# Forward pass through convolution, sparse-attention, differential-attention and feed-forward blocks

A Trainium2 kernel in Tile, and a series of changes to it. Each change is traced through the code, then its result is given.

The residual `x` stays in SBUF as eight 128-row blocks of 256 tokens, and the phases in `PHASES` update it one after another. `Stream` loads weight chunks by DMA into four `raw` slots and splits most of them into F32R `hi` and `lo` tiles, from which three matmuls per product rebuild near-fp32 precision in PSUM banks. `step` interleaves matmul quanta with the splitting of the next two split chunks and with the pending post-processing of the previous step, mostly on the Vector and Scalar engines. Tracked reads and writes of tiles order the engines. Each tag has a fixed number of slots, and a slot returns only after the last access to its tile.

## The kernel

This version passes the check below. Parts that the changes do not touch are left out, as marked.

~~~python
import math
from contextlib import ExitStack
import numpy as np
import concourse.bass as bass
import concourse.tile as tile
from concourse import mybir
from concourse._compat import with_exitstack
F32 = mybir.dt.float32
F32R = mybir.dt.float32r
I32 = mybir.dt.int32
AF = mybir.ActivationFunctionType
ALU = mybir.AluOpType
AX = mybir.AxisListType
T = 256
D = 1024
KD = D // 128
DFF = 2816
NFF = DFF // 128
EPS = 1e-6
NEG = -1e30
CLAMP = -1e29
WIN = (2, 4, 8, 16)
NCMP = 15
CB = 32
NSLOPE = [2.0 ** (-8.0 * i / 16) for i in range(1, 17)]
DSLOPE = [2.0 ** (-8.0 * i / 8) for i in range(1, 9)]
LAM_INIT = 0.8 - 0.6 * math.exp(-0.3)
RING_RAW, RING_HI, RING_LO = 4, 3, 3
CW = 2048
NKM = 6
GAP_WIN = 2
KMAN = 0
DTAIL = ((0, 2), (1, 2), (2, 2), (3, 2), (0, 3), (1, 3), (2, 3), (3, 3))
DPREP = (7, 11, 13)
DORD = (("dqk", 0), ("dv", 0), ("dqk", 1), ("dqk", 2), ("dqk", 3), ("dv", 1))
DNORM = ((0, 1, 2, 4, 5),) * 4
DSEQ = ("S0", "M0", "S1", "X0", "M1", "G0", "X1", "T0", "G1", "T1", "V0", "V1", "N1", "N2", "N3", "O")
DAT = ((14, 14, 15, 15, 15, 16, 16, 17, 17, 18, 18, 19, 20, 21, 22, 23),
       (30, 30, 31, 31, 31, 32, 32, 33, 33, 34, 34, 35, 36, 37, 38, 39),
       (38, 38, 39, 39, 39, 40, 40, 41, 41, 42, 48, 48, 49, 50, 51, 52),
       (46, 46, 47, 47, 47, 48, 48, 49, 49, 50, 52, 52, 53, 54, 55, 56))
ET = mybir.EngineType
MAN = {ET.PE, ET.DVE, ET.Activation}
ADA_AT = {("win", 6): [(0, 8, 1)], ("win", 7): [(0, 9, 1)], ("win", 8): [(0, 10, 1)], ("win", 9): [(0, 11, 1)],
          ("win", 10): [(1, 0, 1)], ("wout", 0): [(1, 1, 0)], ("wout", 1): [(1, 2, 0)], ("wout", 2): [(1, 3, 0)],
          ("gap", 0): [(1, 4, 1), (1, 5, 1), (1, 6, 1), (1, 7, 1)]}
ADA_PE = [(l, j) for v in ADA_AT.values() for l, j, pe in v if pe]
URG = 300
RS_A, RS_B, RS_C = 0.3755206278511626, -3.334403276049452, 4.9973733441164345
# ... lines 50 to 53 left out
    def add(self, name, n):
        self.cols[name] = (self.n, n)
        self.n += n
CL = Layout()
for _n, _w in (("ident", 128), ("ones", 128), ("nbias", 384),
               ("cbias", 30), ("valid", 2), ("invalid", 2), ("corr", 64), ("nsl", 32), ("nsl4", 32), ("invs", 16), ("invd", 32)):
    CL.add(_n, _w)
PL = Layout()
# ... lines 62 to 65 left out
NC0, NP0 = 256, 88
def weave(prep, post):
    hi, lo = prep
    n, m = len(lo), len(post)
# ... lines 70 to 79 left out
class Stream:
    def __init__(self, nc, pool):
# ... lines 82 to 85 left out
        self.npd = 0
    def add(self, ap, cols, split=True):
        self.src.append((ap, cols, split))
        self.raw.append(None)
        self.hl.append(None)
        self.done.append(False)
        return len(self.src) - 1
    def pump(self):
        while self.nd < len(self.src) and (self.nd < RING_RAW or self.done[self.nd - RING_RAW]):
            i = self.nd
            ap, cols, _ = self.src[i]
            t = self.pool.tile([128, CW], F32, tag="raw", name=f"raw{i}", bufs=RING_RAW)
# ... lines 98 to 102 left out
    def finish(self, i):
        self.done[i] = True
        self.pump()
    def ahead(self, i, n):
        while n and i + 1 < len(self.src):
            i += 1
            n -= self.src[i][2]
        return i
    def prep(self, upto):
        nc = self.nc
        hi, lo = [], []
        while self.npd <= min(upto, len(self.src) - 1):
# ... lines 115 to 119 left out
            def alloc(i=i):
                h = self.pool.tile([128, CW], F32R, tag="hi", name=f"hi{i}", bufs=RING_HI)
                l = self.pool.tile([128, CW], F32R, tag="lo", name=f"lo{i}", bufs=RING_LO)
# ... lines 123 to 125 left out
            for p in range(npiece):
                def fh(i=i, p=p, w=w, alloc=alloc):
# ... lines 128 to 130 left out
                    nc.scalar.copy(self.hl[i][0][:, sl], self.raw[i][:, sl])
                def fl(i=i, p=p, w=w, last=(p == npiece - 1)):
                    h, l = self.hl[i]
                    sl = slice(p * w, (p + 1) * w)
# ... lines 135 to 140 left out
PHASES = ("first", 0, "nsa", 1, 2, "diff", 3)
@with_exitstack
def body(ctx: ExitStack, tc, d, out, phases=PHASES):
    nc = tc.nc
    V, A, PE = nc.vector, nc.scalar, nc.tensor
    sb = ctx.enter_context(tc.tile_pool(name="sb", bufs=1))
    ps = ctx.enter_context(tc.tile_pool(name="ps", bufs=1, space=bass.MemoryType.PSUM))
    st = Stream(nc, sb)
    def mm(o, lhsT, rhs, start, stop):
        PE.matmul(o, lhsT, rhs, start=start, stop=stop, skip_group_check=True)
    def mm3(o, wh, wl, ah, al, start, stop):
        mm(o, wh, ah, start, False)
        mm(o, wh, al, False, False)
        mm(o, wl, ah, False, stop)
    def t512(name, dt=F32):
        return sb.tile([128, 512], dt, tag="t512", name=name, bufs=8)
    def t256(name):
        return sb.tile([128, 256], F32, tag="t256", name=name, bufs=4)
    def tiny(name, n):
        return sb.tile([128, 64], F32, tag="tiny", name=name, bufs=12)[:, :n]
    def pmm(name):
        return ps.tile([128, 512], F32, tag="mm", name=name, bufs=4)
    def p_s(name):
        return ps.tile([128, 512], F32, tag="s", name=name, bufs=2)
    def p_pt(name):
        return ps.tile([128, 512], F32, tag="pt", name=name, bufs=1)
    def p_o(name):
        return ps.tile([128, 512], F32, tag="o", name=name, bufs=1)
    cst = sb.tile([128, CL.n], F32, name="cst")
    par = sb.tile([128, PL.n], F32, name="par")
    x = sb.tile([128, KD, T], F32, name="x")
    xh = sb.tile([128, KD, T], F32R, name="xh")
    xl = sb.tile([128, KD, T], F32R, name="xl")
    S2 = sb.tile([128, 512], F32, name="S2")
    rB = sb.tile([128, T], F32, name="rB")
    def C(name):
        o, n = CL.cols[name]
        return cst[:, o:o + n]
    def P(name):
        o, n = PL.cols[name]
        return par[:, o:o + n]
    regA = sb.tile([128, NFF * T], F32, tag="regA", name="regA0")
    cact = regA[:, 0:1024]
    wpool = regA[:, 1024:2048]
    Y = regA[:, 2048:4096]
    scr = regA[:, 4096:5120]
    regB = sb.tile([128, NFF * T], F32R, tag="regB", name="regB0")
# ... lines 188 to 195 left out
    sid = {}
    def add(key, ap, cols, split=True):
        sid[key] = st.add(ap, cols, split)
    def add_first():
# ... lines 200 to 215 left out
        for j in range(4):
            add(("wout", 1, j), d["wout"][1, j], 2048)
    def add_ffn(n):
        for j in range(NFF):
            add(("fin", n, j), d["fin"][n, j], 2048)
        for j in range(4):
            for q, (k0, k1) in enumerate(FK):
                add(("fout", n, j, q), d["fout"][n, j, :, k0 * 256:k1 * 256], (k1 - k0) * 256)
    FK = ((0, 8), (8, 15), (15, 22))
    def add_nsa():
        for nm in ("kc", "vc"):
            add((nm,), d["n_" + nm], 2048)
        for nm in ("nk", "w1", "nq0", "w1b", "nv", "gt", "nq1"):
            if nm[:2] == "w1":
                o = 2 * (nm == "w1b")
                for i in range(o, o + 2):
                    add(("w1", i), d["n_w1"][i], 2048, False)
            elif nm == "gt":
                add(("gt",), d["n_gt"], 8 * 128)
            else:
                for i in range(2):
                    add((nm, i), d[nm][i], 2048)
        for i in range(4):
            add(("no", i), d["n_out"][i], 2048)
    def add_diff():
        for nm, g in DORD:
            for i in range(2):
# ... lines 243 to 246 left out
        for i in range(4):
            add(("do", i), d["d_out"][i], 2048)
    adds = {"first": add_first, "nsa": add_nsa, "diff": add_diff}
    for ph in phases:
        add_ffn(ph) if ph in range(4) else adds[ph]()
# ... lines 252 to 255 left out
    LA = 2
    def run(quanta, pre=(), bg=()):
        for f in pre:
            f()
        n, m, e = len(quanta), len(bg), 0
        for i, q in enumerate(quanta):
            q()
            while e < (i + 1) * m // n:
                bg[e]()
                e += 1
        while e < m:
            bg[e]()
            e += 1
    def urgent(f):
        def g():
            with tc.high_priority(URG):
                f()
        return g
    def in_order(on):
# ... lines 275 to 277 left out
        elif state.get("man"):
            state.pop("man").__exit__(None, None, None)
    def step(key, quanta, post, pre=(), extra_bg=(), keep=False):
        i = sid[key] if key is not None else None
        preps = st.prep(st.ahead(i, LA)) if i is not None else ([], [])
        pend = list(state["pend"])
        extra_bg = [urgent(f) for f in extra_bg]
        run(quanta, pre, weave(preps, pend + list(extra_bg)))
        state["pend"] = list(post)
    def pair_quanta(pt, key, ah, al, ks, koff=0, first=True, last=True, order="j", per=4):
        seq = []
        if order == "j":
# ... lines 290 to 294 left out
            def f(a=a):
                h, l = st.hl[sid[key]]
                for n in range(a, min(a + per, len(seq))):
                    j, k = seq[n]
                    w = slice(k * 256 + j * 128, k * 256 + (j + 1) * 128)
                    if order == "j":
                        s_ = first and k == ks[0]
                    else:
                        s_ = first and n == 0
                    mm3(pt[:, j * 256:(j + 1) * 256], h[:, w], l[:, w], ah(k + koff), al(k + koff),
                        s_, last and k == ks[-1])
            out.append(f)
        return out
    X_H = lambda k: xh[:, k, :]
    X_L = lambda k: xl[:, k, :]
    def rsqrt(y, v, scratch):
        a, b = scratch
        V.tensor_scalar(y.bitcast(I32), v.bitcast(I32), -0.5, float(0x5F3759DF), op0=ALU.mult, op1=ALU.add)
# ... lines 313 to 319 left out
    tok = {}
    def stats(halves, given=None):
        cell = {"p": given}
        def a():
            p = p_s("ssq")
            n = 0
            for t_ in range(2):
                for hf in range(halves):
                    mm(p[:, t_:t_ + 1], S2[:, hf * 256 + t_ * 128:hf * 256 + (t_ + 1) * 128], C("ones")[:, 0:1],
                       n == 0, True)
                    n += 1
            cell["p"] = p
# ... lines 332 to 345 left out
        return [a, b, c]
    def post_x(j, g):
        def a():
            for k in (2 * j, 2 * j + 1):
                A.activation(xh[:, k, :], x[:, k, :], AF.Copy, scale=g[:, k:k + 1])
        def b():
            for k in (2 * j, 2 * j + 1):
                V.scalar_tensor_tensor(xl[:, k, :], x[:, k, :], g[:, k:k + 1], xh[:, k, :].bitcast(F32),
                                       op0=ALU.mult, op1=ALU.subtract)
        return [a, b] + squares(j)
# ... lines 356 to 369 left out
    def first():
        mod = sb.tile([128, 2, 24], F32, name="mod")
        G1 = sb.tile([128, 2, 8], F32, name="G1")
        SH = sb.tile([128, 2, 8], F32, name="SH")
        GP = sb.tile([128, 2, 8], F32, name="GP")
# ... lines 375 to 394 left out
        def ada(l, j):
            def part(i):
                def f():
                    r = st.raw[sid["ada", l, j]]
                    V.tensor_tensor_reduce(out=scr, in0=r[:, i * 1024:(i + 1) * 1024], in1=cact, scale=1.0, scalar=0.0,
                                           op0=ALU.mult, op1=ALU.add, accum_out=mod[:, l, 2 * j + i:2 * j + i + 1])
                    if i == 1:
                        st.finish(sid["ada", l, j])
                        ada_fin(l, j, mod[:, l, 2 * j:2 * j + 2])
                return f
# ... lines 405 to 407 left out
            def f():
                c["t"] = t256("hx")
                V.scalar_tensor_tensor(c["t"], x[:, k, :], G1[:, l, k:k + 1], rB, op0=ALU.mult, op1=ALU.mult)
                A.activation(xh[:, k, :], c["t"], AF.Identity, bias=SH[:, l, k:k + 1])
# ... lines 412 to 415 left out
        pp = [sb.tile([128, 384], F32, name=f"pp{i}", tag="P", bufs=5)[:, 0:16 + T] for i in range(2)]
        zp = sb.tile([128, 384], F32, name="zp", tag="P", bufs=5)[:, 0:2 + T]
# ... lines 418 to 458 left out
        def post_uc(pt, l, j):
            def a():
                u = t256("u")
                A.copy(u, pt[:, 0:256])
                V.tensor_tensor(zp[:, 2:], pt[:, 256:512], u, op=ALU.mult)
            def b():
                w = P("w_conv")[:, (l * 4 + j) * 3:(l * 4 + j) * 3 + 3]
                c1, c2, c3 = t256("c1"), t256("c2"), sb.tile([128, 384], F32, tag="PT", name="cv", bufs=3)[:, 0:256]
# ... lines 467 to 471 left out
        def post_bg(pt, l, j):
            def a():
                sg = t256("sga")
                A.activation(sg, pt[:, 256:512], AF.Silu)
                q = t256("cq")
                V.tensor_tensor(q, conv[j], sg, op=ALU.mult)
                y = t256("ya")
                V.tensor_tensor(y, pt[:, 0:256], q, op=ALU.mult)
                split_y(y, j)
            return [a]
        ycell = {}
        Yt = [Y[:, t_ * 1024:(t_ + 1) * 1024] for t_ in range(2)]
        def post_y(pv, half):
            def a():
                if half == 0:
                    ycell["ss"] = tiny("ssy", 4)
                for t_ in range(2):
                    q = 2 * half + t_
                    sq = t512("sq")
                    A.activation(sq, pv[t_], AF.Square, accum_out=ycell["ss"][:, q:q + 1])
                    if half == 0:
                        A.copy(Yt[t_][:, 0:512], pv[t_])
                    else:
                        V.tensor_copy(Yt[t_][:, 512:1024], pv[t_])
                if half == 0:
                    ycell["v"] = tiny("vy", 2)
                    V.tensor_scalar(ycell["v"], ycell["ss"][:, 0:2], 1.0 / D, EPS, op0=ALU.mult, op1=ALU.add)
            return [a]
        def norm_y():
            ss, v = ycell["ss"], ycell["v"]
            V.scalar_tensor_tensor(v, ss[:, 2:4], 1.0 / D, v, op0=ALU.mult, op1=ALU.add)
            y = tiny("ry", 2)
            rsqrt(y, v, (tiny("ya", 2), tiny("yb", 2)))
            dg = t256("dgy")
            for t_ in range(2):
                V.tensor_scalar(dg[:, t_ * 128:(t_ + 1) * 128], C("ident"), y[:, t_:t_ + 1], None, op0=ALU.mult)
            ycell["dg"] = dg
        def add_y(l, j):
            def a():
                p = pmm("yT")
                for k in (2 * j, 2 * j + 1):
                    for t_ in range(2):
                        o = (k % 2) * 256 + t_ * 128
                        mm(p[:, o:o + 128], Yt[t_][:, k * 128:(k + 1) * 128], ycell["dg"][:, t_ * 128:(t_ + 1) * 128],
                           True, True)
                for k in (2 * j, 2 * j + 1):
                    V.scalar_tensor_tensor(x[:, k, :], p[:, (k % 2) * 256:(k % 2 + 1) * 256], GP[:, l, k:k + 1], x[:, k, :],
                                           op0=ALU.mult, op1=ALU.add)
            return [a]
        def sq_pe(j):
            def a():
                sq = t512("sq")
                A.activation(sq, x[:, 2 * j:2 * j + 2, :].rearrange("p k t -> p (k t)"), AF.Square)
                if j == 0:
                    ycell["ssq"] = p_o("ssq")
                for i in range(2):
                    for t_ in range(2):
                        mm(ycell["ssq"][:, t_:t_ + 1], sq[:, i * 256 + t_ * 128:i * 256 + (t_ + 1) * 128], C("ones")[:, 0:1],
                           j == 0 and i == 0 and t_ == 0, j == 3 and i == 1)
            return [a]
        def y_quanta(pv, l, m):
            half, part = m % 2, 1 - m // 2
            seq = [(t_, i) for t_ in range(2) for i in range(4)]
# ... lines 535 to 538 left out
                def f(a0=a0):
                    h, lo = st.hl[sid["wout", l, m]]
                    for t_, i in seq[a0:a0 + 2]:
                        k = part * 4 + i
                        tsl = slice(k * 256 + t_ * 128, k * 256 + (t_ + 1) * 128)
                        w = slice(i * 512, (i + 1) * 512)
                        mm(pv[t_], yh[:, tsl], h[:, w], k == 4, False)
                        mm(pv[t_], yl[:, tsl], h[:, w], False, False)
                        mm(pv[t_], yh[:, tsl], lo[:, w], False, k == 3)
                out_.append(f)
            return out_
        def ada_pe(l, j, bank=p_s):
            cell = {}
            def f():
                r = st.raw[sid["ada", l, j]]
                p = cell["p"] = bank("ad")
                for k in range(8):
                    g = k % 3
                    mm(p[g * 32:(g + 1) * 32, 0:256], cst_c[:, k, :], r[:, k * 256:(k + 1) * 256], k < 3, k > 4)
                t_ = cell["t"] = t256("adr")
                A.copy(t_[0:96], p[0:96, 0:256])
                st.finish(sid["ada", l, j])
# ... lines 561 to 565 left out
            return [f, g]
        def ada_at(nm, j):
            fs = []
            for l, i, pe in ADA_AT.get((nm, j), ()):
                fs += ada_pe(l, i) if pe else ada(l, i)
            return fs
        cst_c = sb.tile([128, 8, 32], F32, name="cst_c")
# ... lines 573 to 589 left out
                def f(i=i):
                    h, l = st.hl[sid["wk", k]]
                    for j in range(2):
                        w = slice(i * 256 + j * 128, i * 256 + (j + 1) * 128)
                        mm3(kpt[i][:, j * 256:(j + 1) * 256], h[:, w], l[:, w], X_H(k), X_L(k), k == 0 and j == 0, k == 7)
# ... lines 595 to 602 left out
        for l in range(2):
# ... lines 604 to 619 left out
            for j in range(NKM if l == 0 else 0, 12):
                key = ("win", l, j)
                pt = pmm("win")
                ex = []
                if l == 0:
                    ex = [f for p_ in back[:2] for f in p_] + ada_at("win", j)
                    back = back[2:]
                elif 6 <= j < 10:
                    ex = ada(1, 2 + j)
                post = win_post(pt, j)
                step(key, pair_quanta(pt, key, X_H, X_L, range(8), order="k" if j == 0 else "j"), post, extra_bg=ex)
                in_order(False)
            pvs = [[pmm("y0"), pmm("y1")], [p_pt("y2"), p_o("y3")]]
            for m in range(4):
                ex = ada_at("wout", m) if l == 0 else []
                step(("wout", l, m), y_quanta(pvs[m % 2], l, m), post_y(pvs[0], 0) if m == 2 else [], extra_bg=ex)
            run([], state["pend"])
            state["pend"] = []
            in_order(True)
            run([], post_y(pvs[1], 1))
            norm_y()
            if l == 0:
                gap = [ada_pe(l_, i, pmm) for l_, i, _ in ADA_AT["gap", 0]]
                gap = [f for n in range(0, len(gap), 2) for q in zip(*gap[n:n + 2]) for f in q]
                run([], gap[:4])
                for j in range(4):
                    run([], add_y(l, j))
                for j in range(4):
                    run([], sq_pe(j))
                chain, bc = stats(0, ycell["ssq"])[1:]
                run([], [chain] + gap[4:6] + [bc] + gap[6:])
                hs = [make_h(1, k) for k in range(8)]
                hs = [hs[0][0]] + [f for k in range(7) for f in (hs[k + 1][0], hs[k][1])] + [hs[7][1]]
                run([], hs)
            else:
                for j in range(4):
                    run([], add_y(l, j) + post_x(j, P("ffn1")[:, 0:8]))
                state["pend"] = stats(2)
    def boundary():
        pend = state["pend"]
        cut = len(pend) - 3
        state["pend"] = []
        return pend[:cut], pend[cut:]
    def ffn(n, gnext, final=False):
        gh = sb.tile([128, NFF * T], F32R, tag="regA", name=f"gh{n}")
        gl = sb.tile([128, NFF * T], F32R, tag="regB", name=f"gl{n}")
        def post_in(pt, j):
            cell = {}
            def a():
                t_ = t512("ab")
                V.tensor_tensor(two(t_), two(pt), rb2(), op=ALU.mult)
                cell["t"] = t_
# ... lines 672 to 693 left out
        G_H = lambda k: gh[:, k * 256:(k + 1) * 256]
        G_L = lambda k: gl[:, k * 256:(k + 1) * 256]
        def post_out(pt, j):
            def a():
                xx = x[:, 2 * j:2 * j + 2, :].rearrange("p k t -> p (k t)")
                V.scalar_tensor_tensor(xx, pt, 0.5, xx, op0=ALU.mult, op1=ALU.add)
                if final:
                    nc.sync.dma_start(out[:, 2 * j:2 * j + 2], x[:, 2 * j:2 * j + 2, :])
# ... lines 702 to 716 left out
    def factors(ssq, n, mul, nm):
# ... lines 718 to 728 left out
        return f
    def tok_quanta(pv, key, half, ahead=False):
        seq = [(t_, i) for t_ in range(2) for i in range(4)]
        if ahead:
# ... lines 733 to 735 left out
            def f(a0=a0):
                h, l = st.hl[sid[key]]
                for t_, i in seq[a0:a0 + 2]:
                    k = half * 4 + i
                    tsl = slice(t_ * 128, (t_ + 1) * 128)
                    w = slice(i * 512, (i + 1) * 512)
                    mm(pv[t_], xh[:, k, tsl], h[:, w], k == 0, False)
                    mm(pv[t_], xl[:, k, tsl], h[:, w], False, False)
                    mm(pv[t_], xh[:, k, tsl], l[:, w], False, k == 7)
            out_.append(f)
        return out_
    def norm_tok(pv, mul, dst, nm):
        cell = {}
        def a():
            ss = tiny(nm + "s", 16).rearrange("p (t h) -> p t h", t=2)
            for t_ in range(2):
                sq = t512("hsq")
                A.activation(sq, pv[t_], AF.Square)
                V.tensor_reduce(ss[:, t_], sq.rearrange("p (h c) -> p h c", h=8), axis=AX.X, op=ALU.add)
            cell["ss"] = ss
# ... lines 756 to 765 left out
        def e(n):
            def f():
                p = p_pt(nm + "T")
                for j in range(2):
                    for t_ in range(2):
                        PE.transpose(p[:, j * 256 + t_ * 128:j * 256 + (t_ + 1) * 128],
                                     cell["qn"][t_][:, (2 * n + j) * 128:(2 * n + j + 1) * 128], C("ident"))
                dst[n](p)
            return f
        return [a, b, c, e(0), e(1)]
    def tr_unit(u, eng=None):
        def f():
            p = p_pt("PT")
            for i in range(3):
                PE.transpose(p[:, i * 128:(i + 1) * 128], u["s"][:, i * 128:(i + 1) * 128], C("ident"))
            s_ = sb.tile([128, 384], F32, tag="PT", name="PTs", bufs=3)
            A.copy(s_, p[:, 0:384])
            u["pt"] = s_
        return f
    def pipeline(units, lag_x=1, lag_t=2, lag_v=3):
        n = len(units)
        slots = []
        for s_ in range(n + lag_v):
            sl = []
            if s_ < n:
                sl += [units[s_]["S"], units[s_]["M"], units[s_]["X"]]
            if 0 <= s_ - lag_x < n:
                sl += [units[s_ - lag_x]["G"]]
            if 0 <= s_ - lag_t < n:
                sl += [units[s_ - lag_t]["T"]]
            if 0 <= s_ - lag_v < n:
                sl += [units[s_ - lag_v]["V"]]
            slots.append([f for f in sl if f is not None])
        return slots
    def post_res(pt, j, gnext):
        def a():
            xx = x[:, 2 * j:2 * j + 2, :].rearrange("p k t -> p (k t)")
            V.tensor_tensor(xx, pt, xx, op=ALU.add)
        return [a] + post_x(j, gnext)
    def out_proj(key, oh, ol, gnext, plan, rest):
        O_H = lambda k: oh[:, k * 256:(k + 1) * 256]
        O_L = lambda k: ol[:, k * 256:(k + 1) * 256]
        pts = [pmm(f"op{i}") for i in range(3)]
        pq = lambda i, ks, first, last, per=4: pair_quanta(pts[i], (key, i), O_H, O_L, ks, first=first, last=last,
                                                           order="k", per=per)
        pend = list(state["pend"])
        state["pend"] = []
        for n, (ks, bg) in enumerate(plan):
            qs = [q for i in range(3) for q in pq(i, ks, n == 0, False, 2)]
            if n == 0:
                run(qs, weave(st.prep(sid[key, 0] + 2), []), pend + [urgent(f) for f in bg])
            else:
                run(qs, (), [urgent(f) for f in bg])
        run(pq(0, rest, False, True))
        run(pq(1, rest, False, True), (), weave(st.prep(sid[key, 0] + 3), post_res(pts[0], 0, gnext)))
        run(pq(2, rest, False, True), (), post_res(pts[1], 1, gnext))
        state["pend"] = post_res(pts[2], 2, gnext)
        pt = pmm("op3")
        step((key, 3), pair_quanta(pt, (key, 3), O_H, O_L, range(8), order="j"), post_res(pt, 3, gnext))
        state["pend"] = state["pend"] + stats(2)
    def nsa():
        ra = sb.tile([128, NFF * T], F32, tag="regA", name="nsaA")
        rb = sb.tile([128, NFF * T], F32R, tag="regB", name="nsaB")
        oh, ol = rb[:, 0:2048], rb[:, 2048:4096]
        kwin = ra[:, 0:512].rearrange("p (i c) -> p i c", i=2)
        ksel = ra[:, 512:512 + 544].rearrange("p (i c) -> p i c", i=2)
# ... lines 832 to 836 left out
        qhat = [ra[:, 1056:1568]] + [sb.tile([128, 512], F32, tag="qhat", name=f"qhat{g}", bufs=3) for g in range(1, 4)]
        gq = sb.tile([128, 2], F32, name="gq")
        gk0 = sb.tile([128, 1], F32, name="gk0")
        pcp = [sb.tile([128, 256], F32, tag="pcp", name=f"pcp{i}", bufs=2) for i in range(2)]
        vct = sb.tile([128, 256], F32, name="vct")
# ... lines 842 to 850 left out
        def post_c(pt, pi):
            def a():
                rv = rB[:, None, :]
                lo = c2[pi][0:64].rearrange("p (a b) t -> p a b t", b=2)
                hi = c2[pi][64:128].rearrange("p (a b) t -> p a b t", b=2)
                V.tensor_tensor(lo[:, :, 0, 1:257], two(pt)[0:64], rv[0:64].to_broadcast([64, 2, T]), op=ALU.mult)
                V.tensor_tensor(hi[:, :, 1, 0:256], two(pt)[64:128], rv[64:128].to_broadcast([64, 2, T]), op=ALU.mult)
                nc.gpsimd.dma_start(hi[:, :, 0, 0:256], lo[:, :, 0, 1:257])
                nc.gpsimd.dma_start(lo[:, :, 1, 1:257], hi[:, :, 1, 0:256])
            return [a]
        def fill_kcp(half):
            def f():
                kp = []
# ... lines 864 to 874 left out
            return f
        def w1_q(half):
            out_ = []
            for a0 in range(0, 8, 2):
                def f(a0=a0):
                    if half == 0 and a0 == 0:
                        cell["hid"] = p_s("hid")
                    for i in (a0, a0 + 1):
                        for pi in range(2):
                            r = st.raw[sid["w1", 2 * half + pi]]
                            mm(cell["hid"][pi * 64:(pi + 1) * 64, 0:256], cell["kcp", half][pi][:, i * 60:i * 60 + 64],
                               r[:, i * 256:(i + 1) * 256], half == 0 and i == 0, half == 1 and i == 7)
                    if a0 == 6:
                        st.finish(sid["w1", 2 * half])
                        st.finish(sid["w1", 2 * half + 1])
# ... lines 890 to 908 left out
        def ktilde_a():
# ... lines 910 to 912 left out
            kk = sb.tile([128, 128], F32, tag="ge", name="kk", bufs=3)
            V.tensor_copy(kk[:, 0:60], p[:, 0:60])
            sq = sb.tile([128, 128], F32, tag="ge", name="ksq", bufs=3)
# ... lines 916 to 937 left out
        step(("vc",), pair_quanta(pt, ("vc",), X_H, X_L, range(8)), post_c(pt, 1) + [fill_kcp(0), fill_kcp(1)])
        def k_dst(b):
            def f(p):
                o = ksel[:, :, 16:272] if b == 0 else kwin
                A.activation(o, two(p), AF.Copy, scale=gq[:, b:b + 1])
            return f
        def q_dst(g):
            return lambda p: A.copy(qhat[g], p)
        def group(key, post, ahead=False, bg0=(), bg1=()):
            pv = [pmm(key + "0"), pmm(key + "1")]
            step((key, 0), tok_quanta(pv, (key, 0), 0, ahead), [], extra_bg=bg0)
            step((key, 1), tok_quanta(pv, (key, 1), 1), post(pv), extra_bg=bg1)
        def post_v(pv):
            def f():
                for t_ in range(2):
                    A.activation(vv[:, t_ * 512:(t_ + 1) * 512], pv[t_], AF.Copy, scale=tok["r"][:, t_:t_ + 1])
            return [f]
        group("nk", lambda pv: norm_tok(pv, None, [k_dst(0), k_dst(1)], "nk"))
        def gt_q():
            p = p_s("gt")
            h, l = st.hl[sid["gt",]]
            for k in range(8):
                w = slice(k * 128, (k + 1) * 128)
                mm3(p[:, 0:256], h[:, w], l[:, w], X_H(k), X_L(k), k == 0, k == 7)
            cell["gt"] = p
        def post_gt():
            g = t256("gt")
            V.tensor_tensor(g[0:48], cell["gt"][0:48, 0:256], rB[0:48], op=ALU.mult)
            cell["gs"] = g
        def post_gt2():
            p = p_s("gtT")
            for t_ in range(2):
                PE.transpose(p[:, t_ * 48:(t_ + 1) * 48], cell["gs"][0:48, t_ * 128:(t_ + 1) * 128],
                             C("ident")[0:48, 0:48])
            A.activation(gts, p[:, 0:96], AF.Tanh, scale=0.5)
            V.tensor_scalar(gts, gts, 0.5, 0.5, op0=ALU.mult, op1=ALU.add)
        step(("w1", 1), w1_q(0), [])
        group("nq0", lambda pv: norm_tok(pv, C("invs")[:, 0:8], [q_dst(0), q_dst(1)], "nq0"))
        step(("w1", 3), w1_q(1), [gelu, hid_t, ktilde_a, ktilde_b])
        group("nv", post_v)
        step(("gt",), [gt_q], [post_gt, post_gt2])
        obank = {}
        def gate_view(g, b):
            return gts.rearrange("p (t kv g b) -> p t kv g b", t=2, kv=4, g=4)[:, :, :, g, b]
        def cmp_units(g):
            u = {}
            def b(us):
                s_ = sb.tile([128, 128], F32, tag="ge", name="sc", bufs=3)[:, 0:120].rearrange(
# ... lines 986 to 1011 left out
            def c():
# ... lines 1013 to 1015 left out
                s_ = sb.tile([128, 384], F32, tag="PT", name="PCs", bufs=3)
# ... lines 1017 to 1022 left out
        def pair_unit(g, i, b, cmp_b):
            us = [{}, {}]
            slopes = [NSLOPE[(2 * i + n) * 4 + g] for n in range(2)]
            W = (slice(0, 128), slice(128, 384))
            c0 = 16 if b == 0 else 0
            WS = ((0, 128 + c0), (128 + c0, 384 + 2 * c0))
# ... lines 1029 to 1038 left out
            def M():
# ... lines 1040 to 1048 left out
                for n, u in enumerate(us):
                    u["s"] = sb.tile([128, 384], F32, tag="P", name="P", bufs=5)
# ... lines 1051 to 1059 left out
            def X():
                l = tiny("l", 4)
                for n, u in enumerate(us):
                    for t_, w in enumerate(W):
                        q = 2 * n + t_
                        A.activation(u["s"][:, w], u["s"][:, w], AF.Exp, bias=us[0]["nm"][:, q:q + 1],
                                     scale=slopes[n], accum_out=l[:, q:q + 1])
                us[0]["l"] = l
            def G():
                rc = tiny("rc", 4)
                V.reciprocal(rc, us[0]["l"])
                rv = rc.rearrange("p (n t) -> p n t", n=2)
                gv = gts.rearrange("p (t kv g b) -> p kv t g b", t=2, kv=4, g=4)[:, 2 * i:2 * i + 2, :, g, 1 + b]
                V.tensor_tensor(rv, rv, gv, op=ALU.mult)
                for n, u in enumerate(us):
                    for t_, w in enumerate(W):
                        V.tensor_scalar(u["s"][:, w], u["s"][:, w], rc[:, 2 * n + t_:2 * n + t_ + 1], None, op0=ALU.mult)
            def Tr():
                for u in us:
                    tr_unit(u)()
            def Av():
                if i == 0 and b == 0:
                    obank[g] = p_o("O")
                o = obank[g]
                vo = b * 256 + i * 128
                for kb in range(2):
                    for n, u in enumerate(us):
                        mm(o[n * 64:(n + 1) * 64, i * 256 + kb * 128:(i + 1) * 256],
                           vv[:, kb * 512 + vo + n * 64:kb * 512 + vo + (n + 1) * 64],
                           u["pt"][:, 0:256] if kb == 0 else u["pt"][:, 256:384],
                           i == 0 and b == 0 and kb == 0, kb == 1)
            return {"S": S, "M": M, "X": X, "G": G, "T": Tr, "V": Av}
        def evac(g):
            def f():
                w = slice(g * 512, (g + 1) * 512)
                A.copy(oh[:, w], obank[g])
                V.tensor_tensor(ol[:, w], obank[g], oh[:, w].bitcast(F32), op=ALU.subtract)
            return f
        cmps = [cmp_units(g) for g in range(4)]
        units = [pair_unit(g, i, b, cmps[g][0]) for g in range(4) for b in range(2) for i in range(2)]
        slots = pipeline(units, 1, 1, 2)
        seq = {g: [] for g in range(4)}
        mark = {}
        for s_, sl in enumerate(slots):
            g, r = s_ // 4, s_ % 4
            lst = seq[min(g, 3)]
            lst += sl
            if g < 4 and r == 1:
                lst.append(cmps[g][1])
            elif g < 4 and r == 2:
                lst += [cmps[g][2], cmps[g][3]]
            if r == 1 and g >= 1:
                lst += [cmps[g - 1][4], evac(g - 1)]
                mark.setdefault(g, len(lst))
        group("nq1", lambda pv: norm_tok(pv, C("invs")[:, 8:16], [q_dst(2), q_dst(3)], "nq1"),
              bg0=seq[0][:len(seq[0]) // 2], bg1=seq[0][len(seq[0]) // 2:])
        pend_, state["pend"] = state["pend"], []
        run([], (), weave(([], pend_), seq[1]))
        cut = mark[3]
        out_proj("no", oh, ol, P("ffn2")[:, 0:8],
                 [([0, 1], seq[2]), ([2, 3], seq[3][:cut]), ([4, 5], seq[3][cut:])], [6, 7])
    def diff():
        ra = sb.tile([128, NFF * T], F32, tag="regA", name="difA")
        rb = sb.tile([128, NFF * T], F32R, tag="regB", name="difB")
        oh, ol = rb[:, 0:2048], rb[:, 2048:4096]
        vv = ra[:, 0:2048]
        hat = [ra[:, 2048 + (g % 3) * 1024:2048 + (g % 3 + 1) * 1024] for g in range(4)]
        gk = sb.tile([128, 1], F32, name="gk")
        nlam = sb.tile([128, 1], F32, name="nlam")
        gsub = sb.tile([128, 1], F32, name="gsub")
# ... lines 1130 to 1140 left out
        W = (slice(0, 128), slice(128, 384))
        def post_v(pv, vh):
            def f():
                for t_ in range(2):
                    A.activation(vv[:, t_ * 1024 + vh * 512:t_ * 1024 + (vh + 1) * 512], pv[t_], AF.Copy,
                                 scale=tok["r"][:, t_:t_ + 1])
# ... lines 1147 to 1150 left out
        def heads(i):
            c = {"s": [None, None]}
            def S(n):
                def f():
                    ps_ = [p_s("S"), p_s("S")]
                    for t_, w in enumerate(W):
                        for u in range(2):
                            pa = slice(u * 64, u * 64 + 64)
                            mm(ps_[u][:, w], hat[i][pa, n * 256 + t_ * 128:n * 256 + (t_ + 1) * 128],
                               hat[i][pa, 512 + n * 256:512 + n * 256 + (t_ + 1) * 128], True, True)
                    c["p", n] = ps_
                return f
            def M(n):
                def f():
# ... lines 1165 to 1167 left out
                    for u in range(2):
                        t = sb.tile([128, 384], F32, tag="P", name="P", bufs=5)
# ... lines 1170 to 1178 left out
                def f():
                    for u in range(2):
                        for t_, w in enumerate(W):
                            q = n * 4 + u * 2 + t_
                            A.activation(c["s"][n][u][:, w], c["s"][n][u][:, w], AF.Exp, bias=c["nm"][:, q:q + 1],
                                         scale=DSLOPE[2 * i + n], accum_out=c["l"][:, q:q + 1])
# ... lines 1185 to 1198 left out
            def Tr(n):
                def f():
                    p = p_pt("PT")
                    for j in range(3):
                        PE.transpose(p[:, j * 128:(j + 1) * 128], c["s"][n][0][:, j * 128:(j + 1) * 128], C("ident"))
                    c["pt", n] = sb.tile([128, 384], F32, tag="PT", name="PTs", bufs=3)
                    A.copy(c["pt", n], p[:, 0:384])
                return f
            def Av(n):
                def f():
                    if n == 0:
                        c["o"] = p_o("dO")
                    p, o, pt_ = c["o"], n * 256, c["pt", n]
                    v = lambda kb: vv[:, kb * 1024 + (2 * i + n) * 128:kb * 1024 + (2 * i + n + 1) * 128]
                    mm(p[:, o:o + 128], pt_[:, 0:128], v(0), n == 0, True)
                    mm(p[:, o + 128:o + 256], pt_[:, 128:256], v(0), False, False)
                    mm(p[:, o + 128:o + 256], pt_[:, 256:384], v(1), False, True)
# ... lines 1216 to 1280 left out
        O_H = lambda k: oh[:, k * 256:(k + 1) * 256]
        O_L = lambda k: ol[:, k * 256:(k + 1) * 256]
        pts = [None] * 4
        def oq(j, ch):
            def f():
                if pts[j] is None:
                    pts[j] = pmm(f"op{j}")
                h, l = st.hl[sid["do", ch]]
                for k in range(2):
                    for m in range(2):
                        w = slice(k * 1024 + (2 * j + m) * 128, k * 1024 + (2 * j + m + 1) * 128)
                        kk = 2 * ch + k
                        mm3(pts[j][:, m * 256:(m + 1) * 256], h[:, w], l[:, w], O_H(kk), O_L(kk),
                            kk == 0 and m == 0, kk == 7)
# ... lines 1295 to 1337 left out
def _tiles(v):
    return np.asarray(v, np.float32).reshape(-1, 128).T
def _pack(w, cols):
    k = w.shape[0] // 128
    w = w[:, np.asarray(cols).reshape(-1)].reshape(k, 128, -1, 256)
# ... lines 1343 to 1348 left out
def _consts():
# ... lines 1350 to 1353 left out
    c["invs"] = np.tile(np.array([1.0 / NSLOPE[kv * 4 + g] for g in range(4) for kv in range(4)]), (128, 1))
    c["nsl"] = np.tile(np.array([NSLOPE[kv * 4 + g] for g in range(4) for t in range(2) for kv in range(4)]), (128, 1))
    c["nsl4"] = np.tile(np.array([-NSLOPE[(2 * i + n) * 4 + g] for g in range(4) for i in range(2) for n in range(2)
# ... lines 1357 to 1359 left out
    c["invd"] = np.tile(iv.reshape(-1), (128, 1))
# ... lines 1361 to 1371 left out
    c["corr"] = np.tile(np.concatenate([w / np.minimum(i, w) for w in WIN]), (128, 1))
    return np.concatenate([c[n].astype(np.float32).reshape(128, -1) for n in CL.cols], axis=1)
def _layout(inp):
# ... lines 1375 to 1388 left out
    p["kn0"] = np.tile(f("nsa_k_norm_2")[0, 0], 2)[:, None]
    p["kn12"] = np.stack([np.tile(f("nsa_k_norm_2")[0, i], 2) for i in (1, 2)], 1)
    p["qn"] = np.tile(f("nsa_q_norm_2")[0], 2)[:, None]
    p["dqn"] = np.tile(f("diff_q_norm_2")[0], 2)[:, None]
    p["dkn"] = np.tile(f("diff_k_norm_2")[0], 2)[:, None]
# ... lines 1394 to 1424 left out
    for nm, o in (("kc", 1024), ("vc", 1280)):
        r["n_" + nm] = _pack(w, [np.arange(o, o + 256)])[0]
    r["nv"] = _pack_rows(np.concatenate([w[:, 1792:2048], w[:, 2304:2560]], 1), 512)
    r["nk"] = _pack_rows(np.concatenate([w[:, 1536:1792], w[:, 2048:2304]], 1), 512)
    gt = np.zeros((8, 128, 128), np.float32)
    gt[:, :, 0:48] = w[:, 2560:2608].reshape(8, 128, 48)
    r["n_gt"] = np.ascontiguousarray(gt.transpose(1, 0, 2)).reshape(128, 1024)
    hcols = [np.concatenate([np.arange((kv * 4 + g) * 64, (kv * 4 + g + 1) * 64) for kv in range(4)]) for g in range(4)]
    for i in range(2):
        r[f"nq{i}"] = _pack_rows(w[:, np.concatenate(hcols[2 * i:2 * i + 2])], 512)
    w1 = f("nsa_cmp_w1_2")[0]
    w1 = [_pack_rows(w1[i], 256) for i in range(2)]
    r["n_w1"] = np.stack([w1[i % 2][i // 2] for i in range(4)])
    r["n_out"] = _pack(f("nsa_w_out_2")[0][np.concatenate(hcols)], seq4)
    w = f("diff_w_in_2")[0]
    r["d_v"] = np.concatenate([_pack_rows(w[:, 2048 + i * 512:2048 + (i + 1) * 512], 512) for i in range(2)])
    dq = [np.concatenate([blk(2 * g * 128), blk((2 * g + 1) * 128), blk(1024 + 2 * g * 128), blk(1024 + (2 * g + 1) * 128)])
          for g in range(4)]
    r["d_qk"] = np.stack([_pack_rows(w[:, c_], 512) for c_ in dq])
    r["d_out"] = _pack_rows(f("diff_w_out_2")[0], 1024)
    return r
def kernel(**inputs):
# ... lines 1447 to 1451 left out
    for name, a in _layout(inputs).items():
        key = f"in_{name}_dram"
        arrays[key] = a
        d[name] = nc.dram_tensor(key, a.shape, mybir.dt.from_np(a.dtype), kind="ExternalInput").ap()
    out = nc.dram_tensor("out_0_dram", (128, KD, T), F32, kind="ExternalOutput").ap()
# ... lines 1457 to 1462 left out
~~~

## The check

Each version is built for the chip and then run in the instruction-level simulator with its race detector on. The run must end, and the outputs must be finite and agree with the reference within bounds. A version can fail by a data race (a PSUM bank conflict among them), a semaphore race, a deadlock, NaN or inf, wrong values, a read of memory that it has not written, or a refusal by the build. The simulator fills memory that was never written with NaN and refuses most reads of bytes that still belong to an earlier tile. Tile gives a tile its slot at its first write; tiles of one tag take their slots in the order in which the code first writes them, while other ready work may be reordered; a deadlock over slots is found when the kernel is built.

## Change 1, to the kernel above

This one passes the check and is taken as given; a later change starts from it.

~~~diff
--- before.py
+++ after.py
@@ -41,8 +41,8 @@
        (46, 46, 47, 47, 47, 48, 48, 49, 49, 50, 52, 52, 53, 54, 55, 56))
 ET = mybir.EngineType
 MAN = {ET.PE, ET.DVE, ET.Activation}
-ADA_AT = {("win", 6): [(0, 8, 1)], ("win", 7): [(0, 9, 1)], ("win", 8): [(0, 10, 1)], ("win", 9): [(0, 11, 1)],
-          ("win", 10): [(1, 0, 1)], ("wout", 0): [(1, 1, 0)], ("wout", 1): [(1, 2, 0)], ("wout", 2): [(1, 3, 0)],
+ADA_AT = {("win", 6): [(0, 8, 1)], ("win", 7): [(0, 9, 0)], ("win", 8): [(0, 10, 0)], ("win", 10): [(0, 11, 0), (1, 0, 1)],
+          ("wout", 0): [(1, 1, 0), (1, 2, 0)], ("wout", 3): [(1, 3, 0)],
           ("gap", 0): [(1, 4, 1), (1, 5, 1), (1, 6, 1), (1, 7, 1)]}
 ADA_PE = [(l, j) for v in ADA_AT.values() for l, j, pe in v if pe]
 URG = 300
@@ -225,7 +225,7 @@
     def add_nsa():
         for nm in ("kc", "vc"):
             add((nm,), d["n_" + nm], 2048)
-        for nm in ("nk", "w1", "nq0", "w1b", "nv", "gt", "nq1"):
+        for nm in ("nk", "gt", "w1", "nq0", "w1b", "nv", "nq1"):
             if nm[:2] == "w1":
                 o = 2 * (nm == "w1b")
                 for i in range(o, o + 2):
@@ -489,10 +489,7 @@
                     q = 2 * half + t_
                     sq = t512("sq")
                     A.activation(sq, pv[t_], AF.Square, accum_out=ycell["ss"][:, q:q + 1])
-                    if half == 0:
-                        A.copy(Yt[t_][:, 0:512], pv[t_])
-                    else:
-                        V.tensor_copy(Yt[t_][:, 512:1024], pv[t_])
+                    (V.tensor_copy if q == 2 else A.copy)(Yt[t_][:, half * 512:(half + 1) * 512], pv[t_])
                 if half == 0:
                     ycell["v"] = tiny("vy", 2)
                     V.tensor_scalar(ycell["v"], ycell["ss"][:, 0:2], 1.0 / D, EPS, op0=ALU.mult, op1=ALU.add)
~~~

## Change 2, on top of change 1

~~~diff
--- before.py
+++ after.py
@@ -770,9 +770,9 @@
                 dst[n](p)
             return f
         return [a, b, c, e(0), e(1)]
-    def tr_unit(u, eng=None):
+    def tr_unit(u, bank=None):
         def f():
-            p = p_pt("PT")
+            p = p_pt("PT") if bank is None else bank
             for i in range(3):
                 PE.transpose(p[:, i * 128:(i + 1) * 128], u["s"][:, i * 128:(i + 1) * 128], C("ident"))
             s_ = sb.tile([128, 384], F32, tag="PT", name="PTs", bufs=3)
@@ -949,7 +949,6 @@
                 for t_ in range(2):
                     A.activation(vv[:, t_ * 512:(t_ + 1) * 512], pv[t_], AF.Copy, scale=tok["r"][:, t_:t_ + 1])
             return [f]
-        group("nk", lambda pv: norm_tok(pv, None, [k_dst(0), k_dst(1)], "nk"))
         def gt_q():
             p = p_s("gt")
             h, l = st.hl[sid["gt",]]
@@ -968,11 +967,17 @@
                              C("ident")[0:48, 0:48])
             A.activation(gts, p[:, 0:96], AF.Tanh, scale=0.5)
             V.tensor_scalar(gts, gts, 0.5, 0.5, op0=ALU.mult, op1=ALU.add)
-        step(("w1", 1), w1_q(0), [])
+        dl = []
+        def post_nk(pv):
+            f = norm_tok(pv, None, [k_dst(0), k_dst(1)], "nk")
+            dl.extend(f[3:])
+            return f[:3]
+        group("nk", post_nk)
+        step(("gt",), [gt_q], [post_gt, post_gt2])
+        step(("w1", 1), w1_q(0), dl)
         group("nq0", lambda pv: norm_tok(pv, C("invs")[:, 0:8], [q_dst(0), q_dst(1)], "nq0"))
         step(("w1", 3), w1_q(1), [gelu, hid_t, ktilde_a, ktilde_b])
         group("nv", post_v)
-        step(("gt",), [gt_q], [post_gt, post_gt2])
         obank = {}
         def gate_view(g, b):
             return gts.rearrange("p (t kv g b) -> p t kv g b", t=2, kv=4, g=4)[:, :, :, g, b]
@@ -1072,8 +1077,10 @@
                     for t_, w in enumerate(W):
                         V.tensor_scalar(u["s"][:, w], u["s"][:, w], rc[:, 2 * n + t_:2 * n + t_ + 1], None, op0=ALU.mult)
             def Tr():
-                for u in us:
-                    tr_unit(u)()
+                if "ptb" not in cell:
+                    cell["ptb"] = pmm("ptb")
+                for u, bank in zip(us, (None, cell["ptb"])):
+                    tr_unit(u, bank)()
             def Av():
                 if i == 0 and b == 0:
                     obank[g] = p_o("O")
@@ -1094,7 +1101,7 @@
             return f
         cmps = [cmp_units(g) for g in range(4)]
         units = [pair_unit(g, i, b, cmps[g][0]) for g in range(4) for b in range(2) for i in range(2)]
-        slots = pipeline(units, 1, 1, 2)
+        slots = pipeline(units, 1, 2, 3)
         seq = {g: [] for g in range(4)}
         mark = {}
         for s_, sl in enumerate(slots):
@@ -1105,7 +1112,7 @@
                 lst.append(cmps[g][1])
             elif g < 4 and r == 2:
                 lst += [cmps[g][2], cmps[g][3]]
-            if r == 1 and g >= 1:
+            if r == 2 and g >= 1:
                 lst += [cmps[g - 1][4], evac(g - 1)]
                 mark.setdefault(g, len(lst))
         group("nq1", lambda pv: norm_tok(pv, C("invs")[:, 8:16], [q_dst(2), q_dst(3)], "nq1"),
~~~

The change runs the `gt` step right after `nk`, defers two `nk` parts, transposes second heads in a persistent `ptb` bank, and lengthens the pipeline lags, moving `evac` accordingly. Two things are to be checked: whether the five `P` and three `PT` slots serve the longer lags without a circular wait, and whether `evac(g - 1)` follows the last write of `obank[g - 1]` and precedes `obank[g]`.

`M` first writes two `P` tiles per unit, which now live until `Tr` two slots later. Slot s traces `M` of unit s before `Tr` of unit s - 2, so six tiles meet five slots. The sixth waits for the transposes of unit s - 2, whose tiles `G` scaled in slot s - 1, and these need nothing from unit s. `Tr` fills two `PT` tiles that `Av` reads one slot later: with the `PCs` tile of `cmps`, five against three. That wait ends with `Av` of unit s - 3, whose inputs are already copied. The banks `PT` and `ptb` are emptied by unit s - 3's copies. Every wait points to a lower unit, so no circle forms. In `mm`, `ptb` holds one slot and `op0` to `op2` the other three; `op3` is traced after the last `Tr`.

Unit 4g - 1, the last of group g - 1, runs `Av` in slot 4g + 2, where `r == 2`, and `lst += sl` precedes `evac(g - 1)`. Unit 4g first writes `obank[g]` in slot 4g + 3. The `o` tag has one slot, so that write follows both reads of `evac`. For g = 4, slot 18 is the last of 19 and emits `evac(3)`.

Verdict: it passes the check.

Result: the version passed the check.

## Change 3, on top of change 2

~~~diff
--- before.py
+++ after.py
@@ -236,7 +236,8 @@
                 for i in range(2):
                     add((nm, i), d[nm][i], 2048)
         for i in range(4):
-            add(("no", i), d["n_out"][i], 2048)
+            add(("no", i), d["n_out"][i], 1536)
+        add(("no", 4), d["n_out3"], 2048)
     def add_diff():
         for nm, g in DORD:
             for i in range(2):
@@ -799,26 +800,40 @@
             xx = x[:, 2 * j:2 * j + 2, :].rearrange("p k t -> p (k t)")
             V.tensor_tensor(xx, pt, xx, op=ALU.add)
         return [a] + post_x(j, gnext)
-    def out_proj(key, oh, ol, gnext, plan, rest):
-        O_H = lambda k: oh[:, k * 256:(k + 1) * 256]
-        O_L = lambda k: ol[:, k * 256:(k + 1) * 256]
-        pts = [pmm(f"op{i}") for i in range(3)]
-        pq = lambda i, ks, first, last, per=4: pair_quanta(pts[i], (key, i), O_H, O_L, ks, first=first, last=last,
-                                                           order="k", per=per)
-        pend = list(state["pend"])
-        state["pend"] = []
-        for n, (ks, bg) in enumerate(plan):
-            qs = [q for i in range(3) for q in pq(i, ks, n == 0, False, 2)]
-            if n == 0:
-                run(qs, weave(st.prep(sid[key, 0] + 2), []), pend + [urgent(f) for f in bg])
-            else:
-                run(qs, (), [urgent(f) for f in bg])
-        run(pq(0, rest, False, True))
-        run(pq(1, rest, False, True), (), weave(st.prep(sid[key, 0] + 3), post_res(pts[0], 0, gnext)))
-        run(pq(2, rest, False, True), (), post_res(pts[1], 1, gnext))
-        state["pend"] = post_res(pts[2], 2, gnext)
-        pt = pmm("op3")
-        step((key, 3), pair_quanta(pt, (key, 3), O_H, O_L, range(8), order="j"), post_res(pt, 3, gnext))
+    def out_proj(key, oh, ol, gnext, plan):
+        pts = [None] * 4
+        def oq(j, ch):
+            def part(k):
+                def f():
+                    if pts[j] is None:
+                        pts[j] = pmm(f"op{j}")
+                    h, l = st.hl[sid[key, ch]]
+                    kk = 2 * ch + k
+                    o = slice(kk * 256, (kk + 1) * 256)
+                    for m in range(2):
+                        w = slice(k * 768 + (2 * j + m) * 128, k * 768 + (2 * j + m + 1) * 128)
+                        mm3(pts[j][:, m * 256:(m + 1) * 256], h[:, w], l[:, w], oh[:, o], ol[:, o],
+                            kk == 0 and m == 0, kk == 7)
+                return f
+            def last(k):
+                def f():
+                    if pts[3] is None:
+                        pts[3] = pmm("op3")
+                    h, l = st.hl[sid[key, 4]]
+                    o = slice(k * 256, (k + 1) * 256)
+                    for m in range(2):
+                        w = slice(k * 256 + m * 128, k * 256 + (m + 1) * 128)
+                        mm3(pts[3][:, m * 256:(m + 1) * 256], h[:, w], l[:, w], oh[:, o], ol[:, o], k == 0 and m == 0, k == 7)
+                return f
+            return [last(2 * ch), last(2 * ch + 1)] if j == 3 else [part(0), part(1)]
+        def res(j):
+            return [lambda i=i: post_res(pts[j], j, gnext)[i]() for i in range(4)]
+        for qs, upto, bg, post in plan:
+            pend, state["pend"] = state["pend"], []
+            hi, lo = st.prep(st.ahead(sid[key, 1], upto)) if upto else ([], [])
+            qs = [q for j, ch in qs for q in oq(j, ch)]
+            run(qs, (), weave((hi, lo), pend + [urgent(f) for f in bg]))
+            state["pend"] = [f for j in post for f in res(j)]
         state["pend"] = state["pend"] + stats(2)
     def nsa():
         ra = sb.tile([128, NFF * T], F32, tag="regA", name="nsaA")
@@ -1120,8 +1135,11 @@
         pend_, state["pend"] = state["pend"], []
         run([], (), weave(([], pend_), seq[1]))
         cut = mark[3]
+        c_ = range(3)
         out_proj("no", oh, ol, P("ffn2")[:, 0:8],
-                 [([0, 1], seq[2]), ([2, 3], seq[3][:cut]), ([4, 5], seq[3][cut:])], [6, 7])
+                 [([(j, 0) for j in c_], 1, seq[2], ()), ([(j, 1) for j in c_], 2, seq[3][:cut], ()),
+                  ([(j, 2) for j in c_], 3, seq[3][cut:], ()), ([(0, 3)], 0, (), (0,)), ([(1, 3)], 4, (), (1,)),
+                  ([(2, 3)], 0, (), (2,)), ([(3, ch) for ch in range(4)], 5, (), (3,))])
     def diff():
         ra = sb.tile([128, NFF * T], F32, tag="regA", name="difA")
         rb = sb.tile([128, NFF * T], F32R, tag="regB", name="difB")
@@ -1439,7 +1457,9 @@
     w1 = f("nsa_cmp_w1_2")[0]
     w1 = [_pack_rows(w1[i], 256) for i in range(2)]
     r["n_w1"] = np.stack([w1[i % 2][i // 2] for i in range(4)])
-    r["n_out"] = _pack(f("nsa_w_out_2")[0][np.concatenate(hcols)], seq4)
+    w = f("nsa_w_out_2")[0][np.concatenate(hcols)]
+    r["n_out"] = np.ascontiguousarray(w[:, :768].reshape(4, 2, 128, 768).transpose(0, 2, 1, 3)).reshape(4, 128, 1536)
+    r["n_out3"] = _pack(w, seq4[3:])[0]
     w = f("diff_w_in_2")[0]
     r["d_v"] = np.concatenate([_pack_rows(w[:, 2048 + i * 512:2048 + (i + 1) * 512], 512) for i in range(2)])
     dq = [np.concatenate([blk(2 * g * 128), blk((2 * g + 1) * 128), blk(1024 + 2 * g * 128), blk(1024 + (2 * g + 1) * 128)])
~~~

The change repacks the `no` weights into four 1536-column chunks and one 2048-column chunk, and rewrites `out_proj` around a plan of (output, chunk) pairs. Two things are to be checked: whether each `hi` and `lo` slot has had its last read issued before `st.prep` reuses it, and whether the slices in `part` and `last` match the layouts of `n_out` and `n_out3`.

The two `nq1` steps have split `no` 0 and 1, and `st.ahead(sid[key, 1], upto)` with `upto` 1 adds `no` 2: three chunks for three slots. The second plan entry puts `no` 3 into the slot of `no` 0, which only the first entry's pairs `(j, 0)` read. The third puts `no` 4 after `no` 1. `upto` 4 follows `no` 2, whose pairs ended in the third entry, and `upto` 5 follows `no` 3, last read by `(2, 3)` one entry before. `last` reads only `st.hl[sid[key, 4]]`. Every reused slot has had its last read issued.

Chunk `ch` of `n_out` holds at column k * 768 + c the weight row ch * 256 + k * 128 + p. `part` slices `k * 768 + (2 * j + m) * 128` and pairs it with `oh` block `kk = 2 * ch + k`, the same rows. `n_out3` comes from `_pack`, and `last` uses `k * 256 + m * 128`, the indexing of `pair_quanta`. One start at `kk == 0 and m == 0` serves both halves: the Trainium skill's page "PSUM — Partial Sum Buffer" states that it clears the bits of the whole 2 KiB bank.

Verdict: it passes the check.

Result: the version passed the check.

## Change 4, to the kernel above

~~~diff
--- before.py
+++ after.py
@@ -479,41 +479,44 @@
                 V.tensor_tensor(y, pt[:, 0:256], q, op=ALU.mult)
                 split_y(y, j)
             return [a]
-        ycell = {}
+        ysm = sb.tile([128, 8], F32, name="ysm")
+        ycell = {"ss": ysm[:, 0:4], "v": ysm[:, 4:6], "y": ysm[:, 6:8]}
         Yt = [Y[:, t_ * 1024:(t_ + 1) * 1024] for t_ in range(2)]
-        def post_y(pv, half):
+        def post_y(pv):
             def a():
-                if half == 0:
-                    ycell["ss"] = tiny("ssy", 4)
                 for t_ in range(2):
-                    q = 2 * half + t_
                     sq = t512("sq")
-                    A.activation(sq, pv[t_], AF.Square, accum_out=ycell["ss"][:, q:q + 1])
-                    if half == 0:
-                        A.copy(Yt[t_][:, 0:512], pv[t_])
-                    else:
-                        V.tensor_copy(Yt[t_][:, 512:1024], pv[t_])
-                if half == 0:
-                    ycell["v"] = tiny("vy", 2)
-                    V.tensor_scalar(ycell["v"], ycell["ss"][:, 0:2], 1.0 / D, EPS, op0=ALU.mult, op1=ALU.add)
+                    A.activation(sq, pv[t_], AF.Square, accum_out=ycell["ss"][:, t_:t_ + 1])
+                    A.copy(Yt[t_][:, 0:512], pv[t_])
+                V.tensor_scalar(ycell["v"], ycell["ss"][:, 0:2], 1.0 / D, EPS, op0=ALU.mult, op1=ALU.add)
             return [a]
-        def norm_y():
-            ss, v = ycell["ss"], ycell["v"]
-            V.scalar_tensor_tensor(v, ss[:, 2:4], 1.0 / D, v, op0=ALU.mult, op1=ALU.add)
-            y = tiny("ry", 2)
-            rsqrt(y, v, (tiny("ya", 2), tiny("yb", 2)))
-            dg = t256("dgy")
-            for t_ in range(2):
-                V.tensor_scalar(dg[:, t_ * 128:(t_ + 1) * 128], C("ident"), y[:, t_:t_ + 1], None, op0=ALU.mult)
-            ycell["dg"] = dg
+        def norm_y(pv, t_):
+            def a():
+                ss = ycell["ss"][:, 2 + t_:3 + t_]
+                sq = t512("sq")
+                A.activation(sq, pv[t_], AF.Square, accum_out=ss)
+                V.tensor_copy(Yt[t_][:, 512:1024], pv[t_])
+            def b():
+                if t_ == 0:
+                    ycell["dg"] = t256("dgy")
+                v, y = ycell["v"][:, t_:t_ + 1], ycell["y"][:, t_:t_ + 1]
+                V.scalar_tensor_tensor(v, ycell["ss"][:, 2 + t_:3 + t_], 1.0 / D, v, op0=ALU.mult, op1=ALU.add)
+                rsqrt(y, v, (tiny("ya", 1), tiny("yb", 1)))
+                V.tensor_scalar(ycell["dg"][:, t_ * 128:(t_ + 1) * 128], C("ident"), y, None, op0=ALU.mult)
+            return [a, b]
+        def y_t(j, t_):
+            def a():
+                if t_ == 0:
+                    ycell["p", j] = pmm("yT")
+                p = ycell["p", j]
+                for k in (2 * j, 2 * j + 1):
+                    o = (k % 2) * 256 + t_ * 128
+                    mm(p[:, o:o + 128], Yt[t_][:, k * 128:(k + 1) * 128], ycell["dg"][:, t_ * 128:(t_ + 1) * 128],
+                       True, True)
+            return [a]
         def add_y(l, j):
             def a():
-                p = pmm("yT")
-                for k in (2 * j, 2 * j + 1):
-                    for t_ in range(2):
-                        o = (k % 2) * 256 + t_ * 128
-                        mm(p[:, o:o + 128], Yt[t_][:, k * 128:(k + 1) * 128], ycell["dg"][:, t_ * 128:(t_ + 1) * 128],
-                           True, True)
+                p = ycell["p", j]
                 for k in (2 * j, 2 * j + 1):
                     V.scalar_tensor_tensor(x[:, k, :], p[:, (k % 2) * 256:(k % 2 + 1) * 256], GP[:, l, k:k + 1], x[:, k, :],
                                            op0=ALU.mult, op1=ALU.add)
@@ -630,20 +633,24 @@
                 step(key, pair_quanta(pt, key, X_H, X_L, range(8), order="k" if j == 0 else "j"), post, extra_bg=ex)
                 in_order(False)
             pvs = [[pmm("y0"), pmm("y1")], [p_pt("y2"), p_o("y3")]]
-            for m in range(4):
+            for m in range(3):
                 ex = ada_at("wout", m) if l == 0 else []
-                step(("wout", l, m), y_quanta(pvs[m % 2], l, m), post_y(pvs[0], 0) if m == 2 else [], extra_bg=ex)
-            run([], state["pend"])
+                step(("wout", l, m), y_quanta(pvs[m % 2], l, m), post_y(pvs[0]) if m == 2 else [], extra_bg=ex)
+            qs = y_quanta(pvs[1], l, 3)
+            work = weave(st.prep(st.ahead(sid["wout", l, 3], LA)), state["pend"] + (ada_at("wout", 3) if l == 0 else []))
             state["pend"] = []
+            run(qs[:2], (), work)
             in_order(True)
-            run([], post_y(pvs[1], 1))
-            norm_y()
+            n0, n1 = norm_y(pvs[1], 0), norm_y(pvs[1], 1)
+            run(qs[2:], n0)
+            t0, t1 = ([f for j in range(4) for f in y_t(j, t_)] for t_ in range(2))
             if l == 0:
-                gap = [ada_pe(l_, i, pmm) for l_, i, _ in ADA_AT["gap", 0]]
+                gap = [ada_pe(l_, i, b_) for (l_, i, _), b_ in zip(ADA_AT["gap", 0], (p_s, p_s, p_pt, pmm))]
                 gap = [f for n in range(0, len(gap), 2) for q in zip(*gap[n:n + 2]) for f in q]
-                run([], gap[:4])
+                run([], [n1[0]] + t0 + gap[:2] + [n1[1]] + t1)
                 for j in range(4):
                     run([], add_y(l, j))
+                run([], gap[2:4])
                 for j in range(4):
                     run([], sq_pe(j))
                 chain, bc = stats(0, ycell["ssq"])[1:]
@@ -652,9 +659,14 @@
                 hs = [hs[0][0]] + [f for k in range(7) for f in (hs[k + 1][0], hs[k][1])] + [hs[7][1]]
                 run([], hs)
             else:
+                run([], [n1[0]] + t0 + [n1[1]] + t1)
+                px = [post_x(j, P("ffn1")[:, 0:8]) for j in range(4)]
                 for j in range(4):
-                    run([], add_y(l, j) + post_x(j, P("ffn1")[:, 0:8]))
-                state["pend"] = stats(2)
+                    run([], add_y(l, j) + px[j][:1])
+                    if j:
+                        run([], px[j - 1][1:2])
+                run([], px[3][1:2])
+                state["pend"] = [f for q in px for f in q[2:]] + stats(2)
     def boundary():
         pend = state["pend"]
         cut = len(pend) - 3
~~~

The change splits the Y normalisation and transposes by token half, keeps their statistics in `ysm`, interleaves them with the last `wout` quanta and gap work, and defers `post_x` parts in layer 1. Two things are to be checked: whether four live `yT` tiles fit the `mm` slots beside the other users, and whether `norm_y(pvs[1], 0)` reads `pvs[1][0]` after its last accumulating matmul.

`y_t(j, 0)` opens four `yT` tiles, all the slots of `mm`. The earlier `mm` tiles `y0` and `y1` are last read by `post_y(pvs[0])`, which sits in `work` and is traced before `t0`. Until `add_y` nothing else writes an `mm` tile: the first two gap chunks use `p_s`, while `y2` and `y3` lie in `p_pt` and `p_o`. `t1` needs `Yt[1]`, completed by `n1[0]`, and `ycell["dg"]` from `n1[1]`. `add_y(l, j)` then ends each tile's use, and the gap chunk that takes `pmm` comes after those four calls. Layer 1 runs its own `t0`, so `ycell["p", j]` is assigned afresh and no layer 0 tile has a later reader. Four slots are enough.

For `m` = 3, `part` is 0, so its pairs cover k 0 to 3 and finish the sum that `m` = 1 began at k = 4. `seq` lists the four pairs of `t_` = 0 first, two per quantum. `qs[:2]` therefore holds every remaining matmul into `pvs[1][0]`, and `run(qs[:2], (), work)` ends before `run(qs[2:], n0)` traces the Square and the copy. The read sees all 24 matmuls.

Verdict: it passes the check.

Result: the version passed the check.

## Change 5, on top of change 4

~~~diff
--- before.py
+++ after.py
@@ -41,8 +41,8 @@
        (46, 46, 47, 47, 47, 48, 48, 49, 49, 50, 52, 52, 53, 54, 55, 56))
 ET = mybir.EngineType
 MAN = {ET.PE, ET.DVE, ET.Activation}
-ADA_AT = {("win", 6): [(0, 8, 1)], ("win", 7): [(0, 9, 1)], ("win", 8): [(0, 10, 1)], ("win", 9): [(0, 11, 1)],
-          ("win", 10): [(1, 0, 1)], ("wout", 0): [(1, 1, 0)], ("wout", 1): [(1, 2, 0)], ("wout", 2): [(1, 3, 0)],
+ADA_AT = {("win", 6): [(0, 8, 1)], ("win", 7): [(0, 9, 0)], ("win", 8): [(0, 10, 0)], ("win", 10): [(0, 11, 0), (1, 0, 1)],
+          ("wout", 0): [(1, 1, 0), (1, 2, 0)], ("wout", 3): [(1, 3, 0)],
           ("gap", 0): [(1, 4, 1), (1, 5, 1), (1, 6, 1), (1, 7, 1)]}
 ADA_PE = [(l, j) for v in ADA_AT.values() for l, j, pe in v if pe]
 URG = 300
@@ -659,14 +659,9 @@
                 hs = [hs[0][0]] + [f for k in range(7) for f in (hs[k + 1][0], hs[k][1])] + [hs[7][1]]
                 run([], hs)
             else:
-                run([], [n1[0]] + t0 + [n1[1]] + t1)
-                px = [post_x(j, P("ffn1")[:, 0:8]) for j in range(4)]
                 for j in range(4):
-                    run([], add_y(l, j) + px[j][:1])
-                    if j:
-                        run([], px[j - 1][1:2])
-                run([], px[3][1:2])
-                state["pend"] = [f for q in px for f in q[2:]] + stats(2)
+                    run([], add_y(l, j) + post_x(j, P("ffn1")[:, 0:8]))
+                state["pend"] = stats(2)
     def boundary():
         pend = state["pend"]
         cut = len(pend) - 3
~~~

The change reassigns `ada` chunks in `ADA_AT` and replaces the layer 1 branch's `n1`, `t0`, `t1` and `px` runs with a loop of `add_y` and `post_x`. Two things are to be checked: whether each `raw` slot of an `ada` chunk is finished in an order the stream can follow, and whether `ycell["p", j]` holds layer 1's transposed Y when `add_y` reads it.

`ADA_AT` lists (0, 8) to (0, 11) and (1, 0) to (1, 7) once each, in ascending order, and `work` serves `("wout", 3)`. The second part of `ada` and the `f` of `ada_pe` call `st.finish` for their own chunk, but the `raw` slot returns only when that chunk's reads execute. The chunk to follow is (1, 7): as the fourth gap chunk its `bank` is `pmm`.

`ycell["p", j]` is assigned only in `y_t` with `t_ == 0`. The layer 1 branch no longer runs `t0` or `t1`, so `add_y(1, j)` reads layer 0's four `yT` tiles and keeps all four `mm` slots until then. The gap's `ad` tile is the fifth. `add_y(1, j)` cannot come first: it reads `GP` of layer 1, whose chunks (1, 8) to (1, 11) run in `win` steps 6 to 9. Those steps' `pmm("win")` tiles stand behind `ad` in the tag, and their weights pass a `raw` ring in which (1, 7) keeps its slot until `ad` is written. `ad` waits for `yT`, `yT` for `add_y(1, j)`, and that for steps behind `ad`.

Layer 1 would also add layer 0's Y, but the build deadlocks before any value exists.

Verdict: it deadlocks.

Result: the version deadlocked.

~~~text
DeadlockException: Deadlock detected!
Tile ad_1466 (needed by I-1467, InstMatmult from kernel.py::150) is waiting for a slot of tag 'mm' of pool 'ps' (bufs=4); all of that tag's slots are held by yT_1334, yT_1337, yT_1340, yT_1343.
Tile raw43_1477 (needed by I-1478, InstDMACopy from kernel.py::98) is waiting for a slot of tag 'raw' of pool 'sb' (bufs=4); all of that tag's slots are held by raw39_1295, raw40_1357, raw41_1370, raw42_1464.
If the tiles on a line above must be live at the same time, raise bufs= for their tag or give some of them another tag.
  line 1464, in kernel: with _tile.TileContext(nc) as tc:
~~~

## Change 6, on top of change 4

~~~diff
--- before.py
+++ after.py
@@ -659,14 +659,9 @@
                 hs = [hs[0][0]] + [f for k in range(7) for f in (hs[k + 1][0], hs[k][1])] + [hs[7][1]]
                 run([], hs)
             else:
-                run([], [n1[0]] + t0 + [n1[1]] + t1)
-                px = [post_x(j, P("ffn1")[:, 0:8]) for j in range(4)]
                 for j in range(4):
-                    run([], add_y(l, j) + px[j][:1])
-                    if j:
-                        run([], px[j - 1][1:2])
-                run([], px[3][1:2])
-                state["pend"] = [f for q in px for f in q[2:]] + stats(2)
+                    run([], add_y(l, j) + post_x(j, P("ffn1")[:, 0:8]))
+                state["pend"] = stats(2)
     def boundary():
         pend = state["pend"]
         cut = len(pend) - 3
~~~

The change replaces the layer 1 branch's `n1`, `t0`, `t1` run and staggered `px` parts with a loop of `add_y` and full `post_x`, leaving only `stats(2)` pending. Two things are to be checked: whether `ycell["p", j]` holds layer 1's transposed Y when `add_y` reads it, and whether `S2` has every square accumulated before `stats(2)` reads it.

`y_t` is the only function that assigns `ycell["p", j]`, and it does so when `t_ == 0`. Layer 0 runs `t0`; the layer 1 branch now builds `t0` and `t1` but runs neither. `add_y(1, j)` therefore reads the four `yT` tiles of layer 0, and their last access moves from the gap to the end of layer 1. All four `mm` slots stay taken.

In the gap, `gap[4:6]` holds the third and fourth `f`, and the fourth, for (1, 7), opens its `ad` tile with `pmm`: a fifth tile for four slots. The slots return only after `add_y(1, j)`, which multiplies by `GP[:, l, k:k + 1]` of layer 1. Its chunks come from `ex = ada(1, 2 + j)` in `win` steps 6 to 9. Those steps first write `pmm("win")` tiles behind `ad`, and their weights pass four `raw` slots, one kept by (1, 7) until its matmuls run. The circle is closed.

`S2` is in order: each `post_x` ends with `squares(j)`, and all four run before `stats(2)` is pending. The stale Y would also give wrong values, but slots are settled at build time, so the deadlock is met first.

Verdict: it deadlocks.

Result: the version deadlocked.

~~~text
DeadlockException: Deadlock detected!
Tile ad_1499 (needed by I-1500, InstMatmult from kernel.py::150) is waiting for a slot of tag 'mm' of pool 'ps' (bufs=4); all of that tag's slots are held by yT_1367, yT_1370, yT_1373, yT_1376.
Tile raw43_1510 (needed by I-1511, InstDMACopy from kernel.py::98) is waiting for a slot of tag 'raw' of pool 'sb' (bufs=4); all of that tag's slots are held by raw39_1332, raw40_1390, raw41_1403, raw42_1497.
If the tiles on a line above must be live at the same time, raise bufs= for their tag or give some of them another tag.
  line 1464, in kernel: with _tile.TileContext(nc) as tc:
~~~
